# A change to a kernel

A Trainium2 kernel in Tile for eight cores. Each change is traced through the code before it is run; then its result is given, and at the end why.

## The inputs

From the reference program:

~~~python
D_MODEL = 1024
BATCH = 1
SEQ = 256
DEPTH = 1
N_MEM = 256
EPS = 1e-6
GLA_HEADS = 4
GLA_DK = D_MODEL // 16
GLA_DV = D_MODEL // 8
GLA_RANK = 16
GLA_GATE_NORMALIZER = 16.0
GLA_CHUNK = 64
MOBA_HEADS = 4
MOBA_DH = D_MODEL // 16
MOBA_BLOCK = 256
MOBA_TOPK = 3
MOBA_QBLOCK = 128
MEM_HEADS = 4
MEM_DH = D_MODEL // 16
GLA_QK_W = GLA_HEADS * GLA_DK
GLA_V_W = GLA_HEADS * GLA_DV
MOBA_W = MOBA_HEADS * MOBA_DH
MEM_W = MEM_HEADS * MEM_DH
D_MIX = GLA_V_W + MOBA_W + MEM_W
IN_SPLITS = (GLA_QK_W, GLA_QK_W, GLA_V_W, GLA_V_W, GLA_RANK, MOBA_W, MOBA_W, MOBA_W, MEM_W)
D_IN = sum(IN_SPLITS)
N_GROUPS = 4
EXPERTS_PER_GROUP = 8
N_EXPERTS = N_GROUPS * EXPERTS_PER_GROUP
MOE_TOPK = 2
MOE_FF = D_MODEL // 2
MOE_BLOCK = 128
kernel_name = 'hymba_gla_moba_mem_hmoe_layer'
_drawn_inputs = setup_float32
def setup_float32(seed: int = 0) -> dict:
    key = jax.random.key(0)
    ks = jax.random.split(key, 24)
    L = DEPTH
    def nrm(k, shape, fan_in):
        return jax.random.normal(k, shape, jnp.float32) * fan_in ** -0.5
    def gain(k, shape):
        return 1.0 + 0.02 * jax.random.normal(k, shape, jnp.float32)
    return {
        'x': jax.random.normal(ks[0], (BATCH, SEQ, D_MODEL), jnp.float32),
        'mem': jax.random.normal(ks[1], (BATCH, N_MEM, D_MODEL), jnp.float32),
        'attn_norm_g': gain(ks[2], (L, D_MODEL)),
        'mem_norm_g': gain(ks[3], (L, D_MODEL)),
        'w_in': nrm(ks[4], (L, D_MODEL, D_IN), D_MODEL),
        'w_gla_gk': nrm(ks[5], (L, GLA_RANK, GLA_QK_W), GLA_RANK),
        'b_gla_gk': 0.1 * jax.random.normal(ks[6], (L, GLA_QK_W), jnp.float32),
        'gla_out_norm_g': gain(ks[7], (L, GLA_DV)),
        'moba_q_norm_g': gain(ks[8], (L, MOBA_DH)),
        'moba_k_norm_g': gain(ks[9], (L, MOBA_DH)),
        'w_mem_kv': nrm(ks[10], (L, D_MODEL, 2 * MEM_W), D_MODEL),
        'mem_q_norm_g': gain(ks[11], (L, MEM_DH)),
        'mem_k_norm_g': gain(ks[12], (L, MEM_DH)),
        'w_out': nrm(ks[13], (L, D_MIX, D_MODEL), D_MIX),
        'ffn_norm_g': gain(ks[14], (L, D_MODEL)),
        'w_router_group': nrm(ks[15], (L, D_MODEL, N_GROUPS), D_MODEL),
        'b_router_group': 0.01 * jax.random.normal(ks[16], (L, N_GROUPS), jnp.float32),
        'w_router_expert': nrm(ks[17], (L, N_GROUPS, D_MODEL, EXPERTS_PER_GROUP), D_MODEL),
        'b_router_expert': 0.01 * jax.random.normal(ks[18], (L, N_GROUPS, EXPERTS_PER_GROUP), jnp.float32),
        'w_gate': nrm(ks[19], (L, N_EXPERTS, D_MODEL, MOE_FF), D_MODEL),
        'w_up': nrm(ks[20], (L, N_EXPERTS, D_MODEL, MOE_FF), D_MODEL),
        'w_down': nrm(ks[21], (L, N_EXPERTS, MOE_FF, D_MODEL), MOE_FF),
    }
def setup_float32(seed=0):
    import zlib
    import numpy as np
    out = dict(_drawn_inputs(seed))
    spreads = {}
    factors = {'mem_norm_g': 8.0,
     'gla_out_norm_g': 25.131,
     'moba_q_norm_g': 29.929,
     'moba_k_norm_g': 29.432,
     'mem_q_norm_g': 8.0,
     'mem_k_norm_g': 8.0,
     'b_router_group': 62.178,
     'b_router_expert': 25.006,
     'b_gla_gk': 2.903,
     'ffn_norm_g': 8.0}
    for name, (base, spread) in spreads.items():
        noise = np.random.default_rng([zlib.crc32(name.encode()), seed]).standard_normal(out[name].shape)
        drawn = base * np.exp(spread * noise) if base else spread * noise
        out[name] = jnp.asarray(drawn.astype(out[name].dtype))
    for name, factor in factors.items():
        out[name] = (out[name] * factor).astype(out[name].dtype)
    return out
def setup_inputs():
    return {k: jnp.asarray(v).astype(jnp.bfloat16) for k, v in setup_float32(0).items()}
~~~

## The kernel

This version passes the check below. Parts that the changes do not touch are left out, as marked.

~~~python
import numpy as np
import concourse.bass as bass
from concourse import mybir
F32 = mybir.dt.float32
BF = mybir.dt.bfloat16
U8 = mybir.dt.uint8
ALU = mybir.AluOpType
ACT = mybir.ActivationFunctionType
AX = mybir.AxisListType
EPS = 1e-6
NEG = -1.0e30
G8 = [list(range(8))]
CAP = 32
CAP = 32
ORDERED = {mybir.EngineType.PE, mybir.EngineType.Activation, mybir.EngineType.DVE, mybir.EngineType.Pool}
# ... lines 16 to 23 left out
def kernel(tc, ins, outs):
    nc = tc.nc
    V, S, P, T = nc.vector, nc.scalar, nc.gpsimd, nc.tensor
# ... lines 27 to 31 left out
    def behind(later, earlier):
        tc.add_manual_dep(later.ins, earlier.ins.name, NS, reason="order")
    with tc.sbuf_pool(name="sb", bufs=1) as sb, tc.psum_pool(name="pp", bufs=8) as pp:
        def ps(shape, dt=F32, name="ps"):
            return pp.tile(shape, dt, name=name, tag="bank")
        cur = [sb]
        def st(shape, dt, name):
            return cur[0].tile(shape, dt, name=name, tag=name)
        def flat(a):
            return a.rearrange("p a b -> p (a b)")
        pro = tc.manual_schedule(engines=ORDERED)
        pro.__enter__()
        x_sb = st([128, 2, 1024], BF, "x_sb")
        gst = st([8, 128], BF, "gst")
        S.dma_start(out=x_sb[:, 0], in_=ins["x"][0, 0:128])
        nc.sync.dma_start(out=x_sb[:, 1], in_=ins["x"][0, 128:256])
# ... lines 48 to 62 stand in the diff
        P.affine_select(out=trib[:], in_=onesb[:], pattern=[[1, 128]], compare_op=ALU.is_gt, fill=0.0, base=0, channel_multiplier=-1)
        iot = st([128, 32], F32, "iot")
        P.iota(iot[:], pattern=[[1, 32]], base=1000, channel_multiplier=0, allow_small_or_imprecise_dtypes=True)
        if CAP < 32:
            P.memset(iot[:, CAP:32], -5000.0)
        bmask = st([128, 4], F32, "bmask")
# ... lines 69 to 146 stand in the diff
        gh_b = st([128, 2, 64], BF, "gh_b")
        def late_small():
            for b in range(2):
                P.dma_start(out=gh_b[:, b], in_=ins["ffn_norm_g"][0].rearrange("(b r j) -> b r j", b=2, r=8)[b, bass.ds(pid, 1)].rearrange("o j -> (o j)").partition_broadcast(128))
            P.dma_start(out=brb[:, 0:4], in_=ins["b_router_group"][0].partition_broadcast(128))
            P.dma_start(out=brb[:, 4:36], in_=ins["b_router_expert"][0].rearrange("g e -> (g e)").partition_broadcast(128))
        def w_in(c0, n):
            return ins["w_in"][0, :, bass.ds(c0, n)].rearrange("(k p) c -> p k c", p=128)
        def proj_T(pt, W, nt, k):
            for i, a in enumerate((nt.hi, nt.lo)):
                T.matmul(pt, lhsT=W[:, k], rhs=a[k][:], start=(k == 0 and i == 0), stop=(k == 7 and i == 1))
        def proj_tok(pt, W, nt, t):
            for k in range(8):
                for i, a in enumerate((nt.hi, nt.lo)):
                    T.matmul(pt, lhsT=a[k][:, 128 * t:128 * t + 128], rhs=W[:, k], start=(k == 0 and i == 0), stop=(k == 7 and i == 1))
        class Router:
            def load(self):
                self.wrg = st([128, 8, 4], BF, "wrg")
                self.wre = st([128, 4, 64], BF, "wre")
                self.gf = st([128, 8], BF, "gf")
                P.dma_start(out=self.wrg[:], in_=ins["w_router_group"][0].rearrange("(p k) g -> p k g", k=8))
                P.dma_start(out=self.wre[:], in_=ins["w_router_expert"][0].rearrange("g (p k) e -> p g (k e)", k=8))
                P.dma_start(out=self.gf[:], in_=ins["ffn_norm_g"][0].rearrange("(p k) -> p k", k=8))
            def prep(self):
                self.wrh = st([128, 8, 36], BF, "wrh")
                self.wrl = st([128, 8, 36], BF, "wrl")
                wf = st([128, 8, 36], F32, "wf")
                gf = st([128, 8], F32, "gff")
                P.tensor_copy(gf[:], self.gf[:])
                P.tensor_tensor(wf[:, :, 0:4], self.wrg[:], gf[:].unsqueeze(2).to_broadcast([128, 8, 4]), ALU.mult)
                for g in range(4):
                    P.tensor_tensor(wf[:, :, 4 + 8 * g:12 + 8 * g], self.wre[:, g].rearrange("p (k e) -> p k e", k=8), gf[:].unsqueeze(2).to_broadcast([128, 8, 8]), ALU.mult)
                P.tensor_copy(self.wrh[:], wf[:])
                P.tensor_tensor(self.wrl[:], wf[:], self.wrh[:], ALU.subtract)
                self.own = [st([128, 36], BF, "wown%d" % i) for i in range(2)]
                for i, w in enumerate((self.wrh, self.wrl)):
                    P.tensor_copy(self.own[i][:], w[:, bass.ds(pid, 1), :].rearrange("p o c -> p (o c)"))
            def fold_pe(self, wor):
                wv8 = wor[:].rearrange("p (d k) -> p d k", k=8)
                for k in range(8):
                    T.transpose(self.wtp[:, k], wv8[:, :, k], identb[:])
            def fold_ev(self, evac):
                self.wt = st([128, 8, 128], BF, "wt")
                evac(self.wt[:], self.wtp[:])
            def combine(self, wcp):
                self.combine_pe(wcp)
                self.combine_ev(wcp)
            def combine_pe(self, wcp):
                for k in range(8):
                    for i, w in enumerate((self.wrh, self.wrl)):
                        T.matmul(wcp[:], lhsT=self.wt[:, k], rhs=w[:, k], start=(k == 0 and i == 0), stop=(k == 7 and i == 1))
            def combine_ev(self, wcp):
                self.wc = st([128, 36], F32, "wc")
                V.tensor_copy(self.wc[:], wcp[:])
            def logits(self, mx):
                lgp = ps([128, 2, 36], F32, "lgp")
                for t in range(2):
                    tt = slice(128 * t, 128 * t + 128)
                    for i in range(2):
                        T.matmul(lgp[:, t], lhsT=x8T[:, tt], rhs=self.own[i][:], start=i == 0, stop=False)
                    T.matmul(lgp[:, t], lhsT=mx[:, tt], rhs=self.wc[:], start=False, stop=True)
                V.tensor_copy(msgl[:], lgp[:])
        def out_proj(mb, wor):
            m5 = msg1[:].rearrange("p r (t b j) -> p r t b j", t=2, b=2)
            for t in range(2):
                for b in range(2):
                    po = ps([128, 512], F32, "po")
                    T.matmul(po[:], lhsT=mb[:, 128 * t:128 * t + 128], rhs=wor[:, 512 * b:512 * b + 512], start=True, stop=True)
                    (V.tensor_copy if b else S.copy)(m5[:, :, t, b], po[:].rearrange("p (r j) -> p r j", r=8))
        chain = [None]
        def after(d):
            if chain[0] is not None:
                tc.add_manual_dep(d.ins, chain[0].name, NS, reason="order")
            chain[0] = d.ins
# ... lines 221 to 225 left out
        def load(o, i):
            d = after(nc.sync.dma_start(out=o, in_=i))
            if len(bulk) >= 3:
                tc.add_manual_dep(d.ins, bulk[-3].ins.name, SY, reason="throttle")
            bulk.append(d)
        pieces = []
        for e in range(4):
            for b in range(2):
                for w, n in ((wg, "w_gate"), (wu, "w_up")):
                    pieces.append((w[64 * b:64 * b + 64, e], ins[n][0, e].rearrange("(b r j) f -> b j r f", b=2, r=8)[b]))
        for hh in range(2):
            for e in range(4):
                cs = slice(512 * hh, 512 * hh + 512)
                pieces.append((wd[:, e, :, cs], ins["w_down"][0, e, :, cs].rearrange("(k p) f -> p k f", p=128)))
# ... lines 240 to 246 stand in the diff
            wrr = st([128, 8, 128], BF, "wrr")
            wor = st([128, 1024], BF, "wor")
            wgk_b = st([16, 64], BF, "wgk_b")
            bgk_b = st([64, 1], BF, "bgk_b")
            gob = st([128, 1], BF, "gob")
            rt = Router()
            nc.sync.dma_start(out=wlr[:, :, 0:16], in_=ins["w_in"][0, :, 1536:1552].rearrange("(k p) c -> p k c", p=128))
# ... lines 254 to 265 stand in the diff
            P.memset(sgn[0:64], 1.0 / 16)
# ... lines 267 to 274 stand in the diff
            for t in range(2):
# ... lines 276 to 386 stand in the diff
            mem_sb = st([128, 2, 1024], BF, "mem_sb")
            gsm = st([8, 128], BF, "gsm")
            wq2 = st([128, 8, 128], BF, "wq2")
            wkv = st([128, 8, 128], BF, "wkv")
            wmm = st([128, 8, 128], BF, "wmm")
            wor = st([128, 1024], BF, "wor")
            rt = Router()
            for t in range(2):
                nc.sync.dma_start(out=mem_sb[:, t], in_=ins["mem"][0, 128 * t:128 * t + 128])
            nc.sync.dma_start(out=gsm[:], in_=ins["mem_norm_g"][0].rearrange("(k p) -> k p", k=8))
            for o, c0 in ((wq2[:, :, 0:64], 1552), (wq2[:, :, 64:128], 2320), (wkv[:, :, 0:64], 1808), (wkv[:, :, 64:128], 2064)):
                nc.sync.dma_start(out=o, in_=w_in(h * 64 + c0, 64))
            for i in range(2):
                nc.sync.dma_start(out=wmm[:, :, 64 - 64 * i:128 - 64 * i], in_=ins["w_mem_kv"][0, :, bass.ds(h * 64 + 256 * i, 64)].rearrange("(k p) c -> p k c", p=128))
# ... lines 401 to 421 stand in the diff
            P.tensor_tensor(gqk[:], gqf[:, 0:1], gqf[:, 1:2], ALU.mult)
# ... lines 423 to 462 stand in the diff
            s2 = [ps([128, 256], F32, "s2")]
            rt.wtp = ps([128, 8, 128], BF, "wtp")
            s2.append(ps([128, 256], F32, "s2"))
            vp = [ps([128, 2, 64], F32, "vp") for i in range(2)]
# ... lines 467 to 510 stand in the diff
                nms.append(st([128, 1], F32, "nm%d" % i))
                dens.append(st([128, 1], F32, "den%d" % i))
                prs.append(st([128, n], F32, "pr%d" % i))
            def soft_a(i):
                src, n, sc = segs[i]
                V.tensor_reduce(nms[i][:], src, AX.X, ALU.max, negate=True)
                if sc is None:
                    S.activation(prs[i][:], src, ACT.Exp, bias=nms[i][:, 0:1], accum_out=dens[i][:])
                else:
                    V.tensor_scalar(nms[i][:], nms[i][:], sc, None, ALU.mult)
                    S.activation(prs[i][:], src, ACT.Exp, bias=nms[i][:, 0:1], scale=sc, accum_out=dens[i][:])
            def soft_b(i):
                V.reciprocal(dens[i][:], dens[i][:])
                V.tensor_scalar(prs[i][:], prs[i][:], dens[i][:, 0:1], None, ALU.mult)
            vs = st([128, 2, 2, 64], F32, "vs")
            wcp = ps([128, 36], F32, "wcp")
            pts = [ps([128, 384 if i == 0 else 256], F32, "pt") for i in range(3)]
            pTs = [st([128, 384 if i == 0 else 256], F32, "pTs%d" % i) for i in range(3)]
            oT = ps([128, 256], F32, "oT")
            oT2 = ps([128, 256], F32, "oT2")
# ... lines 531 to 537 stand in the diff
            S.copy(vT[0:64], mkv[0:64])
            for t in range(2):
# ... lines 540 to 546 stand in the diff
            T.transpose(pts[0][:, 0:128], prs[0][:], ident[:])
            for j in range(2):
# ... lines 549 to 555 stand in the diff
                T.matmul(oT[0:64, 128:256], lhsT=vs[:, 0, j], rhs=pTs[0][:, 128 + 128 * j:256 + 128 * j], start=j == 0, stop=j == 1)
            soft_b(2)
            rt.combine_pe(wcp)
            soft_b(3)
            for i in range(2):
                for j in range(2):
                    T.transpose(pts[1 + i][:, 128 * j:128 * j + 128], prs[2 + i][:, 128 * j:128 * j + 128], ident[:])
            S.copy(pTs[1][:], pts[1][:])
            V.tensor_copy(pTs[2][:], pts[2][:])
            S.copy(mb[0:64], oT[0:64])
            for i in range(2):
                for j in range(2):
                    T.matmul(oT2[64:128, 128 * i:128 * i + 128], lhsT=vs[:, 1, j], rhs=pTs[1 + i][:, 128 * j:128 * j + 128], start=j == 0, stop=j == 1)
            V.tensor_copy(mx[0:64], oT[0:64])
            rt.combine_ev(wcp)
            S.copy(mb[64:128], oT2[64:128])
            V.tensor_copy(mx[64:128], oT2[64:128])
            out_proj(mb, wor)
            rt.logits(mx)
        cur[0] = sb
        chain[0] = cmp.cond_inst
        for o, i in pieces[3:]:
            load(o, i)
# ... lines 579 to 584 left out
        with tc.collective(replica_groups=G8, shared_outs=[alll[:]], sems=1, stream="l") as cc:
            (recv,) = cc.sems
            cc.remote_dma_broadcast_einops(alll[:], flat(msgl[:]), remote_sem=recv, repeat="R p f -> S p R f")
            cc.wait_inc(recv, 16, acquire=[alll[:]])
        xp = ps([128, 2, 128], F32, "xp")
        T.matmul(flat(xp[:]), lhsT=identb[:], rhs=xsh[:].rearrange("p t b j -> p (t b j)"), start=True, stop=False)
        for r in range(8):
            T.matmul(flat(xp[:]), lhsT=identb[:], rhs=all1[:, r], start=False, stop=r == 7)
# ... lines 593 to 595 left out
        V.tensor_tensor(msg2[:, 0:128].bitcast(BF).rearrange("p (t c) -> p t c", t=2), xp[:], gh_b[:].rearrange("p b j -> p (b j)").unsqueeze(1).to_broadcast([128, 2, 128]), ALU.mult)
# ... lines 597 to 710 left out
        def overflow(mc):
            acc = st([128, 8, 2, 2, 64], F32, "acc")
            V.memset(acc[:], 0.0)
            with tc.For_i(CAP, mc, CAP):
# ... lines 715 to 749 left out
                tr = ps([128, 256], BF, "tr")
# ... lines 751 to 799 left out
        cur[0] = sb
# ... lines 801 to 816 left out
~~~

## The check

Each version is built for the chip and then run in the instruction-level simulator with its race detector on. The run must end, and the outputs must be finite and agree with the reference within bounds. A version can fail by a data race, a semaphore race, a deadlock, NaN or inf, wrong values, a read of memory that it has not written, or a refusal by the build. The simulator fills memory that was never written with NaN and refuses most reads of bytes that still belong to an earlier tile. Tile gives a tile its slot at its first write; tiles of one tag take their slots in the order in which the code first writes them, while other ready work may be reordered; a deadlock over slots is found when the kernel is built. The race detector takes semaphore waits and drains, with what follows from them, as order. Queue order serves between TensorE's matmuls and transposes, except in the row-tile case below; on another engine it does not order a compute instruction's write after an earlier compute instruction's read, whatever the distance. It also counts as data races, when nothing orders them, two engines on one PSUM bank and 32-partition quadrant, reads included; two matmuls from different row tiles of one tiling mode into one bank and quadrant; and two Pool instructions in which different Q7 cores both read or both write the same 16 partitions, the cores being counted from each operand's start partition. A wait on an engine's compute instruction covers its earlier compute instructions. Most reads of SBUF or PSUM bytes last written under another tensor's name are refused, padding included.

## Change 1, to the kernel above

~~~diff
--- before.py
+++ after.py
@@ -48,15 +48,71 @@
         nc.sync.dma_start(out=gst[0:8], in_=ins["attn_norm_g"][0].rearrange("(k p) -> k p", k=8))
         dum = st([128, 512], BF, "dum")
         V.memset(dum[:], 0.0)
+        wlr = st([128, 8, 32], BF, "wlr")
+        V.memset(wlr[:], 0.0)
+        identb = st([128, 128], BF, "identb")
+        P.memset(identb[:], 0.0)
+        P.affine_select(out=identb[:], in_=identb[:], pattern=[[-1, 128]], compare_op=ALU.not_equal, fill=1.0, base=0, channel_multiplier=1)
         pid = nc.partition_id()
         S.preload_act_table_set("natural_log_exp_and_others")
-        wlr = st([128, 8, 32], BF, "wlr")
-        V.memset(wlr[:], 0.0)
         epst = st([128, 1], F32, "epst")
         P.memset(epst[:], EPS)
         ident = st([128, 128], F32, "ident")
         P.memset(ident[:], 0.0)
         P.affine_select(out=ident[:], in_=ident[:], pattern=[[-1, 128]], compare_op=ALU.not_equal, fill=1.0, base=0, channel_multiplier=1)
+        dps = ps([128, 512], F32, "dps")
+        def warm(n, o):
+            for _ in range(n):
+                T.matmul(o, lhsT=dum[:, 0:128], rhs=dum[:, 0:o.shape[1]], start=True, stop=True)
+        warm(3, dps[:])
+        def gains(src, name):
+            gp_ = ps([128, 8], BF, "gtp")
+            T.transpose(gp_[:], src[:], identb[0:8, 0:8])
+            g = st([128, 8], F32, name)
+            V.tensor_copy(g[:], gp_[:])
+            return g
+        def rsqrt(o, v, scale, name):
+            ln = st(list(v.shape), F32, name + "_ln")
+            S.activation(ln[:], v, ACT.Ln, bias=epst[0:v.shape[0], 0:1], scale=scale)
+            S.activation(o, ln[:], ACT.Exp, scale=-0.5)
+        junk = st([128, 1024], BF, "junk")
+        junk2 = st([128, 1024], BF, "junk2")
+        class NT:
+            def __init__(self, src, name):
+                self.src = src
+                self.hi = [st([128, 256], BF, name + "h%d" % k) for k in range(8)]
+                self.lo = [st([128, 256], BF, name + "l%d" % k) for k in range(8)]
+                self.tp = [ps([128, 2, 256], BF, "tp") for b in range(4)]
+            def ev(self, k):
+                g, tp = self.gT[:, k:k + 1], self.tp[k // 2][:, k % 2]
+                S.activation(self.hi[k][:], tp, ACT.Copy, scale=g)
+                V.scalar_tensor_tensor(self.lo[k][:], tp, g, self.hi[k][:], ALU.mult, ALU.subtract)
+            def tr(self, k, t):
+                T.transpose(self.tp[k // 2][:, k % 2, 128 * t:128 * t + 128], self.src[:, t, 128 * k:128 * k + 128], identb[:])
+        EVEN, ODD = (0, 2, 4, 6), (1, 3, 5, 7)
+        xsh = st([128, 2, 2, 64], BF, "xsh")
+        xs8 = st([128, 2, 128], BF, "xs8")
+        x8T = st([128, 256], BF, "x8T")
+        ssx = st([128, 3], F32, "ssx")
+        rsx = st([128, 2], F32, "rsx")
+        V.scalar_tensor_tensor(junk2[:], x_sb[:, 1], 1.0, x_sb[:, 1], ALU.mult, ALU.mult, accum_out=ssx[:, 1:2])
+        S.activation(junk[:, 0:512], x_sb[:, 0, 0:512], ACT.Square, accum_out=ssx[:, 0:1])
+        V.scalar_tensor_tensor(junk2[:, 512:1024], x_sb[:, 0, 512:1024], 1.0, x_sb[:, 0, 512:1024], ALU.mult, ALU.mult, accum_out=ssx[:, 2:3])
+        gtp = ps([128, 8], BF, "gtp")
+        nt = NT(x_sb, "x")
+        for k in range(8):
+            nt.tr(k, 1)
+        T.transpose(gtp[:], gst[:], identb[0:8, 0:8])
+        for k in EVEN + ODD:
+            nt.tr(k, 0)
+        nt.gT = st([128, 8], F32, "gx")
+        V.tensor_copy(nt.gT[:], gtp[:])
+        V.tensor_tensor(ssx[:, 0:1], ssx[:, 0:1], ssx[:, 2:3], ALU.add)
+        for k in EVEN:
+            nt.ev(k)
+        rsqrt(rsx[:], ssx[:, 0:2], 1.0 / 1024, "rsx")
+        for k in ODD:
+            nt.ev(k)
         onesb = st([128, 128], BF, "onesb")
         P.memset(onesb[:], 1.0)
         trib = st([128, 128], BF, "trib")
@@ -69,78 +125,11 @@
         P.memset(bmask[:], 1.0)
         P.affine_select(out=bmask[:], in_=bmask[:], pattern=[[-32, 4]], compare_op=ALU.is_ge, fill=0.0, base=0, channel_multiplier=1)
         P.affine_select(out=bmask[:], in_=bmask[:], pattern=[[32, 4]], compare_op=ALU.is_ge, fill=0.0, base=31, channel_multiplier=-1)
-        dps = ps([128, 512], F32, "dps")
-        def warm(n, o):
-            for _ in range(n):
-                T.matmul(o, lhsT=dum[:, 0:128], rhs=dum[:, 0:o.shape[1]], start=True, stop=True)
-        warm(8, dps[:])
-        def gains(src, name):
-            gp_ = ps([128, 8], BF, "gtp")
-            T.transpose(gp_[:], src[:], identb[0:8, 0:8])
-            g = st([128, 8], F32, name)
-            V.tensor_copy(g[:], gp_[:])
-            return g
-        def rsqrt(o, v, scale, name):
-            ln = st(list(v.shape), F32, name + "_ln")
-            S.activation(ln[:], v, ACT.Ln, bias=epst[0:v.shape[0], 0:1], scale=scale)
-            S.activation(o, ln[:], ACT.Exp, scale=-0.5)
-        junk = st([128, 1024], BF, "junk")
-        junk2 = st([128, 1024], BF, "junk2")
-        def stats(src, name):
-            ss = st([128, 2], F32, name + "ss")
-            S.activation(junk[:], src[:, 0], ACT.Square, accum_out=ss[:, 0:1])
-            V.scalar_tensor_tensor(junk2[:], src[:, 1], 1.0, src[:, 1], ALU.mult, ALU.mult, accum_out=ss[:, 1:2])
-            return ss
-        def diag(ss, name):
-            rs = st([128, 2], F32, name + "rs")
-            rsqrt(rs[:], ss[:], 1.0 / 1024, name)
-            dh = [st([128, 128], BF, name + "dh%d" % t) for t in range(2)]
-            dl = [st([128, 128], BF, name + "dl%d" % t) for t in range(2)]
-            for t in range(2):
-                if name == "m":
-                    S.activation(dh[t][:], identb[:], ACT.Copy, scale=rs[:, t:t + 1])
-                else:
-                    V.tensor_scalar(dh[t][:], identb[:], rs[:, t:t + 1], None, ALU.mult)
-                V.scalar_tensor_tensor(dl[t][:], ident[:], rs[:, t:t + 1], dh[t][:], ALU.mult, ALU.subtract)
-            return dh, dl
-        class NT:
-            def __init__(self, src, dd, gT, name):
-                self.src, self.dd, self.gT, self.tp = src, dd, gT, {}
-                self.hi = [st([128, 256], BF, name + "h%d" % k) for k in range(8)]
-                self.lo = [st([128, 256], BF, name + "l%d" % k) for k in range(8)]
-            def part(self, b):
-                self.tr(b)
-                for k in (2 * b, 2 * b + 1):
-                    self.ev(k)
-            def ev(self, k):
-                g, tp = self.gT[:, k:k + 1], self.tp[k // 2][:, k % 2]
-                S.activation(self.hi[k][:], tp, ACT.Copy, scale=g)
-                V.scalar_tensor_tensor(self.lo[k][:], tp, g, self.hi[k][:], ALU.mult, ALU.subtract)
-            def tr(self, b):
-                tp = self.tp[b] = ps([128, 2, 256], F32, "tp")
-                for kk in range(2):
-                    k = 2 * b + kk
-                    for t in range(2):
-                        for i in range(2):
-                            T.matmul(tp[:, kk, 128 * t:128 * t + 128], lhsT=self.src[:, t, 128 * k:128 * k + 128], rhs=self.dd[i][t][:], start=i == 0, stop=i == 1)
+        pro.__exit__(None, None, None)
         def x_copies():
             for t in range(2):
                 P.tensor_copy(xsh[:, t], x_sb[:, t].rearrange("p (b r j) -> p b r j", b=2, r=8)[:, :, bass.ds(pid, 1), :].rearrange("p b o j -> p b (o j)"))
                 P.tensor_copy(xs8[:, t], x_sb[:, t].rearrange("p (d k) -> p d k", k=8)[:, :, bass.ds(pid, 1)].rearrange("p d o -> p (d o)"))
-        def x_tr():
-            x8p = ps([128, 256], BF, "x8p")
-            for t in range(2):
-                T.transpose(x8p[:, 128 * t:128 * t + 128], xs8[:, t], identb[:])
-            S.copy(x8T[:], x8p[:])
-        xsh = st([128, 2, 2, 64], BF, "xsh")
-        xs8 = st([128, 2, 128], BF, "xs8")
-        x8T = st([128, 256], BF, "x8T")
-        ssx = stats(x_sb, "x")
-        identb = st([128, 128], BF, "identb")
-        V.tensor_copy(identb[:], ident[:])
-        gx = gains(gst, "gx")
-        ddx = diag(ssx, "x")
-        pro.__exit__(None, None, None)
         msg1 = st([128, 8, 256], BF, "msg1")
         msgl = st([128, 2, 36], F32, "msgl")
         brb = st([128, 36], BF, "brb")
@@ -240,7 +229,7 @@
         def early_bulk():
             for o, i in pieces[:3]:
                 nc.sync.dma_start(out=o, in_=i)
-        with tc.If(pid < 4) as cmp, tc.sbuf_pool(name="arm_a", bufs=1) as cur[0]:
+        with tc.If(pid < 4) as cmp, tc.sbuf_pool(name="arm_a", bufs=1) as cur[0], tc.manual_schedule(engines=ORDERED):
             h = pid % 4
             wqk = st([128, 8, 128], BF, "wqk")
             wv = st([128, 8, 128], BF, "wv")
@@ -254,12 +243,20 @@
             nc.sync.dma_start(out=wqk[:, :, 0:64], in_=w_in(h * 64, 64))
             nc.sync.dma_start(out=wqk[:, :, 64:128], in_=w_in(h * 64 + 256, 64))
             nc.sync.dma_start(out=wgk_b[:], in_=ins["w_gla_gk"][0, :, bass.ds(h * 64, 64)])
+            nc.sync.dma_start(out=bgk_b[:], in_=ins["b_gla_gk"][0, bass.ds(h * 64, 64)].unsqueeze(1))
             nc.sync.dma_start(out=wv[:], in_=w_in(h * 128 + 512, 128))
-            nc.sync.dma_start(out=bgk_b[:], in_=ins["b_gla_gk"][0, bass.ds(h * 64, 64)].unsqueeze(1))
+            nc.sync.dma_start(out=wrr[:], in_=w_in(h * 128 + 1024, 128))
             nc.sync.dma_start(out=wor[:], in_=ins["w_out"][0, bass.ds(h * 128, 128)])
-            nc.sync.dma_start(out=wrr[:], in_=w_in(h * 128 + 1024, 128))
             early_bulk()
-            rt.load()
+            onesf = st([128, 256], F32, "onesf")
+            P.memset(onesf[:], 1.0)
+            rep = st([16, 4, 32], BF, "rep")
+            P.tensor_copy(rep[:], identb[0:16, 0:32].unsqueeze(1).to_broadcast([16, 4, 32]))
+            rep2 = st([64, 2, 64], BF, "rep2")
+            P.tensor_copy(rep2[:], identb[0:64, 0:64].unsqueeze(1).to_broadcast([64, 2, 64]))
+            D = st([128, 2, 128], F32, "D")
+            for t in range(2):
+                P.tensor_scalar(D[:, t], ident[:], rsx[:, t:t + 1], None, ALU.mult)
             P.dma_start(out=gob[:], in_=ins["gla_out_norm_g"][0].unsqueeze(1))
             sgn = st([128, 1], F32, "sgn")
             lnq = st([128, 1], F32, "lnq")
@@ -267,8 +264,6 @@
             P.memset(sgn[64:128], -1.0 / 16)
             P.memset(lnq[0:64], float(np.log(0.125)))
             P.memset(lnq[64:128], 0.0)
-            onesf = st([128, 256], F32, "onesf")
-            P.memset(onesf[:], 1.0)
             maskf = st([128, 128], F32, "maskf")
             P.affine_select(out=maskf[:], in_=onesf[:, 0:128], pattern=[[1, 128]], compare_op=ALU.is_ge, fill=0.0, base=0, channel_multiplier=-1)
             mask = st([128, 2, 128], U8, "mask")
@@ -276,111 +271,119 @@
                 P.tensor_copy(mask[:, t], maskf[:])
             am = st([128, 2, 128], F32, "am")
             P.memset(am[:], 0.0)
-            rep = st([16, 4, 32], BF, "rep")
-            P.tensor_copy(rep[:], identb[0:16, 0:32].unsqueeze(1).to_broadcast([16, 4, 32]))
-            rep2 = st([64, 2, 64], BF, "rep2")
-            P.tensor_copy(rep2[:], identb[0:64, 0:64].unsqueeze(1).to_broadcast([64, 2, 64]))
-            bgk = st([128, 1], F32, "bgk")
+            rt.load()
+            x_copies()
             gobf = st([128, 1], F32, "gobf")
-            x_copies()
             P.tensor_copy(gobf[:], gob[:])
             rt.prep()
             late_small()
-            nt = NT(x_sb, ddx, gx, "x")
-            for b in range(4):
-                nt.part(b)
-            x_tr()
+            qkp = ps([128, 256], F32, "qkp")
+            lrp = ps([128, 256], F32, "lrp")
+            rsbp = ps([128, 256], F32, "rsbp")
             gkp = ps([128, 3, 64], F32, "gkp")
+            zp = ps([128, 256], F32, "zp")
+            vp = [ps([128, 128], F32, "vp") for t in range(2)]
+            rp = ps([128, 256], F32, "rp")
+            def lr(ks):
+                for i, a in enumerate((nt.hi, nt.lo)):
+                    for g, k in enumerate(ks):
+                        T.matmul(lrp[32 * g:32 * g + 32], lhsT=wlr[:, k], rhs=a[k][:], start=(ks == EVEN and i == 0), stop=(ks == ODD and i == 1), tile_position=(0, 32 * g))
+            lr(EVEN)
+            for k in EVEN:
+                proj_T(qkp[:], wqk, nt, k)
+            T.matmul(rsbp[:], lhsT=onesf[:, 0:128], rhs=flat(D[:]), start=True, stop=True)
             T.matmul(gkp[:, 0:2], lhsT=rep[:].rearrange("p a b -> p (a b)"), rhs=wgk_b[:].unsqueeze(1).to_broadcast([16, 2, 64]), start=True, stop=True)
             T.matmul(gkp[:, 2, 0:1], lhsT=rep2[:].rearrange("p a b -> p (a b)"), rhs=bgk_b[:], start=True, stop=True)
+            rsb = st([128, 256], F32, "rsb")
+            S.copy(rsb[:], rsbp[:])
+            lr(ODD)
             wgk = st([128, 128], F32, "wgk")
+            bgk = st([128, 1], F32, "bgk")
             V.tensor_copy(wgk[:], gkp[:, 0:2].rearrange("p a b -> p (a b)"))
             V.tensor_copy(bgk[:], gkp[:, 2, 0:1])
-            lrp = ps([128, 256], F32, "lrp")
-            qkp = ps([128, 256], F32, "qkp")
-            def lr(k0):
-                for i, a in enumerate((nt.hi, nt.lo)):
-                    for g in range(4):
-                        T.matmul(lrp[32 * g:32 * g + 32], lhsT=wlr[:, k0 + g], rhs=a[k0 + g][:], start=(k0 == 0 and i == 0), stop=(k0 == 4 and i == 1), tile_position=(0, 32 * g))
-            for k in range(4):
+            lrT = st([128, 256], F32, "lrT")
+            V.tensor_tensor(lrT[:], lrp[:], rsb[:], ALU.mult)
+            for k in (1, 3):
                 proj_T(qkp[:], wqk, nt, k)
-            lr(0)
-            for k in range(4, 7):
+            T.matmul(zp[:], lhsT=wgk[:], rhs=lrT[:], start=True, stop=True)
+            for k in (5, 7):
                 proj_T(qkp[:], wqk, nt, k)
-            lr(4)
-            proj_T(qkp[:], wqk, nt, 7)
-            rt.wtp = ps([128, 8, 128], BF, "wtp")
-            rt.fold_pe(wor)
-            rt.fold_ev(S.copy)
-            lrT = st([128, 256], F32, "lrT")
-            V.tensor_copy(lrT[:], lrp[:])
-            vp = ps([128, 2, 128], F32, "vp")
-            proj_tok(vp[:, 0], wv, nt, 0)
-            zp = ps([128, 256], F32, "zp")
-            T.matmul(zp[:], lhsT=wgk[:], rhs=lrT[:], start=True, stop=True)
             za = st([128, 256], F32, "za")
             zm = st([128, 256], F32, "zm")
+            ze = st([128, 256], F32, "ze")
             S.activation(za[:], zp[:], ACT.Abs, bias=bgk[:, 0:1])
             V.tensor_scalar(zm[:], zp[:], bgk[:, 0:1], 0.0, ALU.add, ALU.min)
-            ze = st([128, 256], F32, "ze")
             S.activation(ze[:], za[:], ACT.Exp, scale=-1.0)
-            lnz = S.activation(ze[:], ze[:], ACT.Ln, bias=1.0)
+            S.activation(ze[:], ze[:], ACT.Ln, bias=1.0)
+            qks = st([128, 2, 128], F32, "qks")
+            V.tensor_tensor(flat(qks[:]), qkp[:], rsb[:], ALU.mult)
+            for k in range(8):
+                proj_T(rp[:], wrr, nt, k)
+            for t in range(2):
+                proj_tok(vp[t][:], wv, nt, t)
             cum = st([128, 2, 128], F32, "cum")
             V.tensor_tensor_scan(flat(cum[:]), zm[:], ze[:], 0.0, ALU.add, ALU.subtract)
-            proj_tok(vp[:, 1], wv, nt, 1)
-            rp = ps([128, 256], F32, "rp")
-            for k in range(8):
-                proj_T(rp[:], wrr, nt, k)
             cb = st([128, 2], F32, "cb")
             V.tensor_scalar(cb[:], cum[:, :, 63], sgn[:, 0:1], -1.0, ALU.mult, ALU.mult)
             V.tensor_scalar(cb[:], cb[:], lnq[:, 0:1], None, ALU.add)
+            fx = st([64, 1], F32, "fx")
+            V.tensor_tensor(fx[:], cum[0:64, 1, 63:64], cum[0:64, 0, 63:64], ALU.subtract)
+            rps = st([128, 256], F32, "rps")
+            V.tensor_tensor(rps[:], rp[:], rsb[:], ALU.mult)
             e12 = st([128, 2, 128], F32, "e12")
             for t in range(2):
                 S.activation(e12[:, t], cum[:, t], ACT.Exp, scale=sgn[:, 0:1], bias=cb[:, t:t + 1])
             ki = st([64, 2, 128], F32, "ki")
             qd = st([64, 2, 128], F32, "qd")
-            V.tensor_tensor(flat(ki[:]), qkp[64:128], flat(e12[64:128]), ALU.mult)
-            V.tensor_tensor(flat(qd[:]), qkp[0:64], flat(e12[0:64]), ALU.mult)
-            fx = st([64, 1], F32, "fx")
-            V.tensor_tensor(fx[:], cum[0:64, 1, 63:64], cum[0:64, 0, 63:64], ALU.subtract)
+            V.tensor_tensor(flat(ki[:]), flat(qks[64:128]), flat(e12[64:128]), ALU.mult)
+            V.tensor_tensor(flat(qd[:]), flat(qks[0:64]), flat(e12[0:64]), ALU.mult)
             S.activation(fx[:], fx[:], ACT.Exp, scale=1.0 / 16)
             v = st([128, 2, 128], F32, "v")
-            behind(S.copy(v[:], vp[:]), lnz)
+            for t in range(2):
+                S.activation(v[:, t], vp[t][:], ACT.Copy, scale=rsx[:, t:t + 1])
             sg = st([128, 256], F32, "sg")
-            behind(S.activation(sg[:], rp[:], ACT.Exp, scale=-1.0), lnz)
-            S.activation(sg[:], sg[:], ACT.Ln, bias=1.0)
-            S.activation(sg[:], sg[:], ACT.Exp, scale=-1.0)
+            x8p = ps([128, 256], BF, "x8p")
+            for t in range(2):
+                T.transpose(x8p[:, 128 * t:128 * t + 128], xs8[:, t], identb[:])
+            rt.wtp = ps([128, 8, 128], BF, "wtp")
+            rt.fold_pe(wor)
             ktp = ps([128, 64], F32, "ktp")
+            apm = ps([128, 2, 128], F32, "apm")
+            sp = ps([64, 128], F32, "sp")
+            op = ps([128, 256], F32, "op")
+            wcp = ps([128, 36], F32, "wcp")
+            osp = ps([128, 256], F32, "osp")
             T.transpose(ktp[:], ki[:, 0], ident[0:64, 0:64])
-            apm = ps([128, 2, 128], F32, "apm")
             for t in range(2):
                 T.matmul(apm[:, t], lhsT=ki[:, t], rhs=qd[:, t], start=True, stop=True)
             kt = st([128, 64], F32, "kt")
             S.copy(kt[:], ktp[:])
+            S.activation(sg[:], rps[:], ACT.Exp, scale=-1.0)
             V.copy_predicated(am[:], mask[:], apm[:])
-            sp = ps([64, 128], F32, "sp")
             T.matmul(sp[:], lhsT=kt[:], rhs=v[:, 0], start=True, stop=True)
             sst = st([64, 128], F32, "sst")
             S.activation(sst[:], sp[:], ACT.Copy, scale=fx[:, 0:1])
-            op = ps([128, 256], F32, "op")
+            S.activation(sg[:], sg[:], ACT.Ln, bias=1.0)
+            S.activation(sg[:], sg[:], ACT.Exp, scale=-1.0)
             T.matmul(op[:, 0:128], lhsT=v[:, 0], rhs=am[:, 0], start=True, stop=True)
             T.matmul(op[:, 128:256], lhsT=v[:, 1], rhs=am[:, 1], start=True, stop=False)
             T.matmul(op[:, 128:256], lhsT=sst[:], rhs=qd[:, 1], start=False, stop=True)
-            V.scalar_tensor_tensor(sg[:], rp[:], gobf[:, 0:1], sg[:], ALU.mult, ALU.mult)
-            rt.combine(ps([128, 36], F32, "wcp"))
+            V.scalar_tensor_tensor(sg[:], rps[:], gobf[:, 0:1], sg[:], ALU.mult, ALU.mult)
             sqo = st([128, 256], F32, "sqo")
             S.activation(sqo[:], op[:], ACT.Square)
-            osp = ps([128, 256], F32, "osp")
             T.matmul(osp[:], lhsT=onesf[:, 0:128], rhs=sqo[:], start=True, stop=True)
             osg = st([128, 256], F32, "osg")
             V.tensor_tensor(osg[:], op[:], sg[:], ALU.mult)
             ors = st([128, 256], F32, "ors")
             rsqrt(ors[:], osp[:], 1.0 / 128, "ors")
+            S.copy(x8T[:], x8p[:])
+            rt.fold_ev(S.copy)
             mx = st([128, 256], F32, "mx")
             mb = st([128, 256], BF, "mb")
             V.tensor_tensor(mb[:], osg[:], ors[:], ALU.mult)
             P.tensor_tensor(mx[:], osg[:], ors[:], ALU.mult)
             out_proj(mb, wor)
+            rt.combine(wcp)
             rt.logits(mx)
         with cmp.Else(), tc.sbuf_pool(name="arm_b", bufs=1) as cur[0], tc.manual_schedule(engines=ORDERED):
             h = pid % 4
@@ -401,21 +404,31 @@
             for i in range(2):
                 nc.sync.dma_start(out=wor[64 * i:64 * i + 64], in_=ins["w_out"][0, bass.ds(h * 64 + 512 + 256 * i, 64)])
             early_bulk()
-            x_copies()
+            bd = st([128, 128], F32, "bd")
+            P.memset(bd[:], 0.0)
+            P.memset(bd[0:64, 0:64], 1.0)
+            P.memset(bd[64:128, 64:128], 1.0)
+            onec = st([128, 64], F32, "onec")
+            P.memset(onec[:], 1.0)
+            sm = st([128, 384], F32, "sm")
+            dist = sm[:, 0:256]
+            P.iota(dist, pattern=[[-1, 256]], base=128, channel_multiplier=1, allow_small_or_imprecise_dtypes=True)
             gq4 = st([128, 2], BF, "gq4")
             for j, pair in enumerate((("moba_q_norm_g", "mem_q_norm_g"), ("moba_k_norm_g", "mem_k_norm_g"))):
                 for i, n in enumerate(pair):
                     P.dma_start(out=gq4[64 * i:64 * i + 64, j:j + 1], in_=ins[n][0].unsqueeze(1))
             slope = st([128, 1], F32, "slope")
             P.dma_start(out=slope[:], in_=slope_tab[bass.ds(h, 1)].rearrange("a p c -> p (a c)"))
-            rt.load()
-            sm = st([128, 384], F32, "sm")
-            dist = sm[:, 0:256]
-            P.iota(dist, pattern=[[-1, 256]], base=128, channel_multiplier=1, allow_small_or_imprecise_dtypes=True)
-            bd = st([128, 128], F32, "bd")
-            P.memset(bd[:], 0.0)
-            P.memset(bd[0:64, 0:64], 1.0)
-            P.memset(bd[64:128, 64:128], 1.0)
+            epx = st([128, 2], F32, "epx")
+            epm = st([128, 2], F32, "epm")
+            rsm = st([128, 2], F32, "rsm")
+            mss = st([128, 3], F32, "mss")
+            V.tensor_scalar(epx[:], ssx[:, 0:2], EPS / 1024, EPS * EPS, ALU.mult, ALU.add)
+            Dx = st([128, 2, 128], F32, "Dx")
+            Dm = st([128, 2, 128], F32, "Dm")
+            for t in range(2):
+                P.tensor_scalar(Dx[:, t], ident[:], epx[:, t:t + 1], 64.0, ALU.mult, ALU.mult)
+            x_copies()
             gqf = st([128, 2], F32, "gqf")
             gqk = st([128, 1], F32, "gqk")
             P.tensor_copy(gqf[:], gq4[:])
@@ -423,40 +436,22 @@
             P.tensor_scalar(gqk[:], gqk[:], 0.125, None, ALU.mult)
             bias = st([128, 384], F32, "bias")
             P.tensor_scalar(dist, dist, slope[:, 0:1], -1.0, ALU.mult, ALU.mult)
+            for t in range(2):
+                P.tensor_scalar(Dm[:, t], ident[:], epm[:, t:t + 1], 64.0, ALU.mult, ALU.mult)
             P.affine_select(out=bias[:, 128:384], in_=dist, pattern=[[-1, 256]], compare_op=ALU.is_ge, fill=NEG, base=128, channel_multiplier=1)
             P.tensor_copy(bias[:, 0:128], bias[:, 256:384])
+            rt.load()
             rt.prep()
             late_small()
             qT = st([128, 256], F32, "qT")
             kT = st([128, 256], F32, "kT")
             mkT = st([128, 256], F32, "mkT")
             vT = st([128, 256], F32, "vT")
-            nt = NT(x_sb, ddx, gx, "x")
-            mss = st([128, 3], F32, "mss")
-            S.activation(junk[:], mem_sb[:, 0], ACT.Square, accum_out=mss[:, 0:1])
-            S.activation(junk[:, 0:512], mem_sb[:, 1, 0:512], ACT.Square, accum_out=mss[:, 1:2])
-            V.scalar_tensor_tensor(junk2[:, 0:512], mem_sb[:, 1, 512:1024], 1.0, mem_sb[:, 1, 512:1024], ALU.mult, ALU.mult, accum_out=mss[:, 2:3])
-            V.tensor_tensor(mss[:, 1:2], mss[:, 1:2], mss[:, 2:3], ALU.add)
-            for b in range(4):
-                nt.tr(b)
-            for k in (0, 2):
-                nt.ev(k)
             q2 = ps([128, 256], F32, "q2")
             kv = ps([128, 256], F32, "kv")
-            proj_T(q2[:], wq2, nt, 0)
-            gm_ = gains(gsm, "gm_")
-            nm = NT(mem_sb, diag(mss[:, 0:2], "m"), gm_, "m")
-            for k in (4, 6, 1, 3, 5, 7):
-                nt.ev(k)
+            gtm = ps([128, 8], BF, "gtm")
             nrp = ps([128, 260], F32, "nrp")
-            proj_T(kv[:], wkv, nt, 0)
-            for k in (2, 4, 6):
-                proj_T(q2[:], wq2, nt, k)
-                proj_T(kv[:], wkv, nt, k)
-            for b in range(4):
-                nm.tr(b)
-                proj_T(q2[:], wq2, nt, 2 * b + 1)
-                proj_T(kv[:], wkv, nt, 2 * b + 1)
+            nm = NT(mem_sb, "m")
             mkv = ps([128, 256], F32, "mkv")
             s1 = ps([128, 384], F32, "s1")
             x8p = ps([128, 256], BF, "x8p")
@@ -467,44 +462,64 @@
             sqq = st([128, 256], F32, "sqq")
             ksq = st([128, 256], F32, "ksq")
             rq = st([128, 2, 2], F32, "rq")
-            nm.ev(0)
-            nm.ev(2)
-            nm.ev(4)
+            S.activation(junk[:], mem_sb[:, 0], ACT.Square, accum_out=mss[:, 0:1])
+            V.scalar_tensor_tensor(junk2[:, 0:512], mem_sb[:, 1, 512:1024], 1.0, mem_sb[:, 1, 512:1024], ALU.mult, ALU.mult, accum_out=mss[:, 2:3])
+            for k in EVEN:
+                proj_T(q2[:], wq2, nt, k)
+            T.transpose(gtm[:], gsm[:], identb[0:8, 0:8])
+            nm.gT = st([128, 8], F32, "gm_")
+            V.tensor_copy(nm.gT[:], gtm[:])
+            for k in EVEN:
+                for t in range(2):
+                    nm.tr(k, t)
+                    nm.tr(k + 1, t)
+            for k in EVEN:
+                proj_T(kv[:], wkv, nt, k)
+            for k in ODD:
+                proj_T(kv[:], wkv, nt, k)
+            for k in ODD:
+                proj_T(q2[:], wq2, nt, k)
+            T.matmul(nrp[0:64, 0:256], lhsT=onec[:], rhs=flat(Dx[:]), start=True, stop=False)
+            for k in EVEN:
+                nm.ev(k)
+            S.activation(ksq[0:64], kv[0:64], ACT.Square)
+            S.activation(junk[:, 0:512], mem_sb[:, 1, 0:512], ACT.Square, accum_out=mss[:, 1:2])
+            V.tensor_tensor(mss[:, 1:2], mss[:, 1:2], mss[:, 2:3], ALU.add)
+            V.tensor_scalar(epm[:], mss[:, 0:2], EPS / 1024, EPS * EPS, ALU.mult, ALU.add)
+            T.matmul(nrp[0:64, 0:256], lhsT=bd[0:64, 0:64], rhs=ksq[0:64], start=False, stop=True)
+            for k in EVEN:
+                proj_T(mkv[:], wmm, nm, k)
+            nm.ev(1)
+            nm.ev(3)
+            S.activation(ksq[0:64], nrp[0:64, 0:256], ACT.Ln, scale=1.0 / 64)
+            S.activation(ksq[0:64], ksq[0:64], ACT.Exp, scale=-0.5)
+            V.tensor_scalar(qT[:], q2[:], gqk[:, 0:1], None, ALU.mult)
+            nm.ev(5)
+            nm.ev(7)
             S.activation(sqq[:], q2[:], ACT.Square)
-            V.tensor_scalar(qT[:], q2[:], gqk[:, 0:1], None, ALU.mult)
-            nm.ev(6)
-            S.activation(ksq[0:64], kv[0:64], ACT.Square)
+            V.tensor_tensor(kT[0:64], kv[0:64], ksq[0:64], ALU.mult)
+            for t in range(2):
+                T.matmul(nrp[:, 256 + 2 * t:258 + 2 * t], lhsT=sqq[:, 128 * t:128 * t + 128], rhs=bd[:].rearrange("p (a b) -> p a b", b=64)[:, :, 0], start=True, stop=True)
+            for k in ODD:
+                proj_T(mkv[:], wmm, nm, k)
+            T.matmul(nrp[64:128, 0:256], lhsT=onec[:], rhs=flat(Dm[:]), start=True, stop=False, tile_position=(0, 64))
+            for t in range(2):
+                S.activation(rq[:, t], nrp[:, 256 + 2 * t:258 + 2 * t], ACT.Ln, bias=epx[:, t:t + 1], scale=1.0 / 64)
+            S.activation(flat(rq[:]), flat(rq[:]), ACT.Exp, scale=-0.5)
             S.copy(vT[64:128], kv[64:128])
-            nm.ev(1)
-            for k in (0, 2):
-                proj_T(mkv[:], wmm, nm, k)
-            for t in range(2):
-                T.matmul(nrp[:, 256 + 2 * t:258 + 2 * t], lhsT=sqq[:, 128 * t:128 * t + 128], rhs=bd[:].rearrange("p (a b) -> p a b", b=64)[:, :, 0], start=True, stop=True)
-            T.matmul(nrp[0:64, 0:256], lhsT=bd[0:64, 0:64], rhs=ksq[0:64], start=True, stop=True)
-            for k in (4, 6):
-                proj_T(mkv[:], wmm, nm, k)
-            rt.fold_pe(wor)
-            nm.ev(3)
-            S.activation(ksq[0:64], nrp[0:64, 0:256], ACT.Ln, bias=epst[0:64, 0:1], scale=1.0 / 64)
-            S.activation(ksq[0:64], ksq[0:64], ACT.Exp, scale=-0.5)
-            rsqrt(rq[:].rearrange("p a b -> p (a b)"), nrp[:, 256:260], 1.0 / 64, "rq")
-            nm.ev(5)
-            V.tensor_tensor(kT[0:64], kv[0:64], ksq[0:64], ALU.mult)
-            nm.ev(7)
-            rt.fold_ev(S.copy)
             T.matmul(s1[:, 0:128], lhsT=qT[0:64, 0:128], rhs=kT[0:64, 0:128], start=True, stop=True)
             T.matmul(s1[:, 128:384], lhsT=qT[0:64, 128:256], rhs=kT[0:64, 0:256], start=True, stop=True)
-            for k in (1, 3, 5, 7):
-                proj_T(mkv[:], wmm, nm, k)
+            S.activation(ksq[64:128], mkv[64:128], ACT.Square)
+            rsqrt(rsm[:], mss[:, 0:2], 1.0 / 1024, "rsm")
+            T.matmul(nrp[64:128, 0:256], lhsT=bd[64:128, 64:128], rhs=ksq[64:128], start=False, stop=True)
             V.scalar_tensor_tensor(sm[:, 0:128], s1[:, 0:128], rq[:, 0, 0:1], bias[:, 0:128], ALU.mult, ALU.add)
             V.scalar_tensor_tensor(sm[:, 128:384], s1[:, 128:384], rq[:, 1, 0:1], bias[:, 128:384], ALU.mult, ALU.add)
-            S.activation(ksq[64:128], mkv[64:128], ACT.Square)
             for t in range(2):
                 T.transpose(x8p[:, 128 * t:128 * t + 128], xs8[:, t], identb[:])
             for t in range(2):
                 T.transpose(vp[0][:, t], vT[64:128, 128 * t:128 * t + 128], ident[64:128, 64:128])
-            T.matmul(nrp[64:128, 0:256], lhsT=bd[64:128, 64:128], rhs=ksq[64:128], start=True, stop=True)
-            warm(3, vp[1][:].rearrange("p a b -> p (a b)"))
+            rt.fold_pe(wor)
+            warm(2, vp[1][:].rearrange("p a b -> p (a b)"))
             segs = [(sm[:, 0:128], 128, None), (sm[:, 128:384], 256, None), (s2[0][:], 256, rq[:, 0, 1:2]), (s2[1][:], 256, rq[:, 1, 1:2])]
             prs, nms, dens = [], [], []
             for i, (src, n, sc) in enumerate(segs):
@@ -531,7 +546,7 @@
             mb = st([128, 256], BF, "mb")
             mx = st([128, 256], F32, "mx")
             soft_a(0)
-            S.activation(ksq[64:128], nrp[64:128, 0:256], ACT.Ln, bias=epst[64:128, 0:1], scale=1.0 / 64)
+            S.activation(ksq[64:128], nrp[64:128, 0:256], ACT.Ln, scale=1.0 / 64)
             S.activation(ksq[64:128], ksq[64:128], ACT.Exp, scale=-0.5)
             soft_a(1)
             V.tensor_tensor(mkT[64:128], mkv[64:128], ksq[64:128], ALU.mult)
@@ -540,7 +555,9 @@
                 T.matmul(s2[t][:], lhsT=qT[64:128, 128 * t:128 * t + 128], rhs=mkT[64:128, 0:256], start=True, stop=True)
             for t in range(2):
                 T.transpose(vp[1][:, t], vT[0:64, 128 * t:128 * t + 128], ident[0:64, 0:64])
-            S.copy(vs[:, 0], vp[0][:])
+            for t in range(2):
+                S.activation(vs[:, 0, t], vp[0][:, t], ACT.Copy, scale=rsx[:, t:t + 1])
+            rt.fold_ev(S.copy)
             S.copy(x8T[:], x8p[:])
             soft_b(0)
             soft_b(1)
@@ -549,7 +566,8 @@
                 T.transpose(pts[0][:, 128 + 128 * j:256 + 128 * j], prs[1][:, 128 * j:128 * j + 128], ident[:])
             soft_a(2)
             soft_a(3)
-            S.copy(vs[:, 1], vp[1][:])
+            for t in range(2):
+                S.activation(vs[:, 1, t], vp[1][:, t], ACT.Copy, scale=rsm[:, t:t + 1])
             S.copy(pTs[0][:], pts[0][:])
             T.matmul(oT[0:64, 0:128], lhsT=vs[:, 0, 0], rhs=pTs[0][:, 0:128], start=True, stop=True)
             for j in range(2):
~~~

### Trace

1. Hunks in order.
 - Prologue: `wlr` and `identb` move up, and `identb` is now built on Pool. `warm(8)` becomes `warm(3)`. `stats` and `diag` go. `NT` becomes plain bf16 transposes into four `tp` banks. `ssx` gets 3 columns and `rsx` is new. The x `ev` calls now run in the prologue.
 - Arm A head: `manual_schedule`, the DMA order, and `onesf`, `rep`, `rep2`, `D` on Pool.
 - Arm A body: `lr(EVEN/ODD)`, `rsbp`/`rsb`, `qks`, `rps`, two `vp` tiles, and a new order of PSUM first writes.
 - Arm B head: `bd`, `onec`, `epx`, `epm`, `rsm`, `mss`, `Dx` and `Dm` on Pool and VectorE.
 - Arm B body: the eps term enters `nrp` by matmul. `nm` is transposed early, and `mss`, `epm` and `rsm` are computed there.
 - Tail: Ln without bias, and `vs` scaled by `rsx` and `rsm`.

2. Prologue PSUM. First writes are `dps`, `tp` 0..3 from `nt.tr(k, 1)`, then `gtp`: 6 of 8 slots. Each `tp` is 2*256*2 = 1024 bytes, inside one bank. `dps` frees after the warm matmuls, `gtp` after `V.tensor_copy(nt.gT[:], gtp[:])`, and each `tp` after its odd `ev`. No slot waits on a later instruction of its own engine.

3. Does ScalarE collide with VectorE on a `tp` bank? `ev(0)`, `ev(2)`, `ev(4)`, `ev(6)` touch banks 0..3. `ev(1)` returns to bank 0, possibly while VectorE still reads it for `lo[0]`. Both accesses go through one tile, and Tile serializes two engines on one bank of a tensor. The transposes write runs of 128 bf16 at even offsets. The Trainium skill's PSUM page says such pairs land at their own addresses.

4. `ssx`: column 1 and column 2 come from VectorE, column 0 from ScalarE. The add merges 2 into 0 before `rsqrt(rsx[:], ssx[:, 0:2], ...)`. `epst` is memset earlier on Pool. All bytes are written first.

5. Arm A arithmetic. `hi` and `lo` now lack the row scale. `D[:, t]` is `ident` times `rsx[:, t]`, so `onesf` transposed times `D` puts rsx[j] on every partition. `lrT`, `qks` and `rps` multiply by `rsb`, and `v` by `rsx` per token. The bias `bgk` is added after the scale. The scaling closes.

6. Arm A accumulation. `lr(EVEN)` with i=0 starts each quadrant 32g, and `lr(ODD)` with i=1 stops it. k runs 0,2,4,6 and then 1,3,5,7 on `a[k]` and `wlr[:, k]`, so all eight k are used. `proj_T` starts at k=0 and stops at k=7, which are still the first and last.

7. Arm A slots by first write: `lrp`, `qkp`, `rsbp`, `gkp`, `zp`, `rp`, `vp0`, `vp1` make eight. `x8p` needs one freed, and `lrp` goes with `lrT`. `wtp` can take that of `rsbp`, `ktp` that of `gkp`, `apm` that of `zp`, and `sp` that of `qkp`; the rest follow `rps` and the `v` copies. Every releasing read depends only on TensorE work earlier in the queue. No cycle appears.

8. Arm B, the `nrp` bank. The group at `nrp[0:64, 0:256]` starts with `onec`/`Dx` and closes with `bd[0:64, 0:64]`. Only then do the two `nrp[:, 256 + 2 * t...]` matmuls start, which clear bits on all four quadrants. Afterwards `nrp[64:128, 0:256]` starts with `Dm` and closes with `bd[64:128, 64:128]`. No open group loses its bits.

9. Row tiles in that bank: the `Dm` matmul uses all rows, the closing one rows 64..127. Is the pair ordered? The ScalarE Ln of `nrp[:, 256...]` follows the `Dm` matmul in the code on the same bank, so it waits for it. `ksq[64:128]` follows that Ln on ScalarE, whose queue is FIFO, and the closing matmul waits for `ksq`. Ordered.

10. The eps algebra. With the scale left out, the norm needs eps/rs^2 = EPS*ss/1024 + EPS*EPS, which is `epx`. `Dx` holds 64 times that, and Ln scales by 1/64. This is right for k; q uses `bias=epx[:, t:t + 1]`.

11. Who writes each operand of the Pool work before it is read? `Dx` reads `epx`, written just above by `V.tensor_scalar(epx[:], ssx[:, 0:2], ...)`. `Dm` is built by `P.tensor_scalar(Dm[:, t], ident[:], epm[:, t:t + 1], 64.0, ALU.mult, ALU.mult)`, placed after the `dist` scaling and before `rt.load()`. Up to that line `epm` has only `epm = st([128, 2], F32, "epm")`, which writes nothing.

12. The only write of `epm` is `V.tensor_scalar(epm[:], mss[:, 0:2], ...)`. It stands much later in the same arm, after `V.tensor_tensor(mss[:, 1:2], ...)`. Could the dependency run forward, with Pool waiting for VectorE? Tile tracks dependencies from the access history as instructions are traced. When the `Dm` instruction is traced, `epm` has no writer, so no read-after-write edge exists. The later VectorE write instead becomes a write after that read. Pool keeps code order under `manual_schedule(engines=ORDERED)`, and by that edge the VectorE write waits for the `Dm` read, so nothing moves `Dm` behind it.

13. Do left-out lines write `epm`? In this stretch the diff and the printed lines cover the whole arm head, and no line there writes it. The name is fresh in this version. For both t=0 and t=1 Pool reads 128 fp32 values that nothing has written, as a tile with no first write behind it. If the read were let through, memory would hold NaN, carried by `Dm` into `nrp[64:128]` and `mkT`.

14. Remaining places. `rsm` is written by `rsqrt` before `vs[:, 1, t]` reads it. `mss` column 2 is written before the add. `gtm` is transposed before its copy. `onec` is memset before use. `Dm` itself is written before its matmul. These close.

15. Weighing: the read of `epm` ahead of its only write is certain on every schedule for the cores in arm B, and it comes ahead of any output. It is expected as a read of never-written memory, noticed at the read or already when the tile without a written slot is met; NaN would be its later consequence. No other fault was found.

Verdict before the run: it reads memory that it has not written, or goes out of bounds (chance of passing: 4 in 100).

### Result

The version read memory that it had not written, or went out of bounds.

~~~text
concourse.bass_interp.WorkerFailure: Worker process crashed during simulation: 5 (exit code 1), 6 (exit code 1), 7 (exit code 1), 8 (exit code 1)
Worker 5 raised RuntimeError: Attempt to read data for sbuf tensor epm_564 (id: 114) accessed memory that's uninitialized
(The other workers' errors are in this exception's `raised`, and on stderr.)
~~~

## Trying a fix

Steps 11 to 13 found this fault. The message's `epm_564` is their `epm`, read by the `Dm` line; workers 5 to 8 fit arm B's four cores. The two `Dm` instructions must be traced after `epm`'s only write and before the `Dm` matmul.

~~~diff
--- before.py
+++ after.py
@@ -437,6 +437,4 @@
             bias = st([128, 384], F32, "bias")
             P.tensor_scalar(dist, dist, slope[:, 0:1], -1.0, ALU.mult, ALU.mult)
-            for t in range(2):
-                P.tensor_scalar(Dm[:, t], ident[:], epm[:, t:t + 1], 64.0, ALU.mult, ALU.mult)
             P.affine_select(out=bias[:, 128:384], in_=dist, pattern=[[-1, 256]], compare_op=ALU.is_ge, fill=NEG, base=128, channel_multiplier=1)
             P.tensor_copy(bias[:, 0:128], bias[:, 256:384])
@@ -487,4 +485,6 @@
             V.tensor_tensor(mss[:, 1:2], mss[:, 1:2], mss[:, 2:3], ALU.add)
             V.tensor_scalar(epm[:], mss[:, 0:2], EPS / 1024, EPS * EPS, ALU.mult, ALU.add)
+            for t in range(2):
+                P.tensor_scalar(Dm[:, t], ident[:], epm[:, t:t + 1], 64.0, ALU.mult, ALU.mult)
             T.matmul(nrp[0:64, 0:256], lhsT=bd[0:64, 0:64], rhs=ksq[0:64], start=False, stop=True)
             for k in EVEN:
~~~

Pool now waits for the VectorE write of `epm`, and the matmul waits for `Dm`. Pool's earlier work in the arm needs nothing that `Dm` produces, so the move closes no cycle. No tile or PSUM slot is added. The risk is a second fault that the early crash hid, a race in the shared `nrp` bank or in arm A, or a numeric bound. The accumulation and slot orders recounted from the code show none. Chance of passing: 82 in 100.

The patched version passed the check.

The run confirms that both moved `Dm` instructions now have a written `epm`, and that no second fault in arm A or arm B stops the check; the patched version was not run on a chip. The patch cures the fault. It gives up the early place of `Dm`, which now also stands behind `rt.prep()` and `late_small()` on Pool. No other printed place needs mending.

## Why change 1 failed

The rule comes from Tile's dependency tracking in traced order: a read traced before any write gets no read-after-write edge, and the later write is ordered behind it. Before the change there was no `epm`; the norm took its epsilon from `epst`, which Pool memsets in the prologue.

A chip would be harmed too (not run): `Dm` would be scaled by whatever lay in the SBUF bytes of `epm`, enter `nrp[64:128, 0:256]` as the epsilon of the memory-key norm, and spoil `mkT` by an amount that depends on the stale bytes.

The trace in hindsight. The forecast before the first run was right, by the right cause. Steps 11 and 12 decided it, and both hold. The message bears out step 13's reading that no left-out line had written `epm` by then. Step 7 closed with "the rest follow" without listing them, and step 9 leaned on a Tile same-bank wait; the patched version keeps those lines, so the check does not object to them. Neither is shown on a chip.

To carry over. When a change adds a scratch tile, in a hand-ordered arm or elsewhere, find its first write in code order and check that each read stands after it, whatever engine reads; outside a `For_i` body or a `tile_critical` section, a later-traced write, on whatever engine, cannot feed an earlier-traced read.
